# Adjustable matmul ordering and filler matmuls in the B-form projection routine `mm_b`, with a zero constant tile to feed them

A Trainium2 kernel in Tile, reviewed for correctness before it was run.

## The reference

~~~python
import math
import jax, jax.numpy as jnp
from jax import lax
import numpy as np
D_MODEL = 2048
BATCH = 1
SEQ = 256
DEPTH = 1
ALPHA = (2.0 * DEPTH) ** 0.25
BETA = (8.0 * DEPTH) ** -0.25
LN_EPS = 1e-5
RMS_EPS = 1e-5
SSD_D_INNER = 2 * D_MODEL
SSD_HEAD_DIM = 64
SSD_N_HEADS = SSD_D_INNER // SSD_HEAD_DIM
SSD_N_GROUPS = 8
SSD_HEADS_PER_GROUP = SSD_N_HEADS // SSD_N_GROUPS
SSD_D_STATE = 128
SSD_CONV_W = 4
SSD_CONV_DIM = SSD_D_INNER + 2 * SSD_N_GROUPS * SSD_D_STATE
SSD_CHUNK = 128
GLA_N_HEADS = 4
GLA_D_KEY = D_MODEL // 2
GLA_D_VALUE = D_MODEL
GLA_HEAD_K = GLA_D_KEY // GLA_N_HEADS
GLA_HEAD_V = GLA_D_VALUE // GLA_N_HEADS
GLA_GATE_RANK = 16
GLA_GATE_NORMALIZER = 16.0
GLA_CHUNK = 64
D_FF = 4 * D_MODEL
IN_SPLIT_SIZES = (SSD_D_INNER, SSD_CONV_DIM, SSD_N_HEADS, GLA_D_KEY, GLA_D_KEY, GLA_D_VALUE, GLA_D_VALUE, GLA_GATE_RANK, D_MODEL, D_MODEL)
D_IN_PROJ = SSD_D_INNER + SSD_CONV_DIM + SSD_N_HEADS + 2 * GLA_D_KEY + 2 * GLA_D_VALUE + GLA_GATE_RANK + 2 * D_MODEL
kernel_name = 'hybrid_ssd_gla_deepnorm'
def _split_cols(a, sizes):
    idx = np.cumsum(np.array(sizes))[:-1].tolist()
    return jnp.split(a, idx, axis=-1)
def layer_norm(x, g, b):
    xf = x.astype(jnp.float32)
    mu = jnp.mean(xf, axis=-1, keepdims=True)
    xc = xf - mu
    var = jnp.mean(xc * xc, axis=-1, keepdims=True)
    y = xc * lax.rsqrt(var + LN_EPS) * g.astype(jnp.float32) + b.astype(jnp.float32)
    return y.astype(x.dtype)
def grouped_rms_norm(y, w, n_groups):
    shp = y.shape
    yf = y.astype(jnp.float32).reshape(shp[:-1] + (n_groups, shp[-1] // n_groups))
    yf = yf * lax.rsqrt(jnp.mean(yf * yf, axis=-1, keepdims=True) + RMS_EPS)
    return (yf.reshape(shp) * w.astype(jnp.float32)).astype(y.dtype)
def causal_depthwise_conv(u, w, b):
    out = lax.conv_general_dilated(
        u, w[:, None, :].astype(u.dtype), window_strides=(1,),
        padding=[(SSD_CONV_W - 1, 0)], dimension_numbers=('NWC', 'WIO', 'NWC'),
        feature_group_count=u.shape[-1])
    return out + b.astype(u.dtype)
def ssd_chunked(xh, dt, A, Bm, Cm):
    Bsz, L = xh.shape[0], xh.shape[1]
    Q = SSD_CHUNK
    nc = L // Q
    G, Hg, P, N = SSD_N_GROUPS, SSD_HEADS_PER_GROUP, SSD_HEAD_DIM, SSD_D_STATE
    x = xh.reshape(Bsz, nc, Q, G, Hg, P)
    dtc = dt.reshape(Bsz, nc, Q, G, Hg)
    Bc = Bm.reshape(Bsz, nc, Q, G, N)
    Cc = Cm.reshape(Bsz, nc, Q, G, N)
    a_cs = jnp.cumsum(dtc * A.reshape(G, Hg), axis=2)
    xdt = x * dtc[..., None]
    mask = jnp.tril(jnp.ones((Q, Q), dtype=bool))[:, :, None, None]
    seg = a_cs[:, :, :, None] - a_cs[:, :, None, :]
    decay = jnp.exp(jnp.where(mask, seg, -jnp.inf))
    cb = jnp.einsum('bcign,bcjgn->bcijg', Cc, Bc)
    y_diag = jnp.einsum('bcijgh,bcjghp->bcighp', cb[..., None] * decay, xdt)
    a_last = a_cs[:, :, -1]
    xw = xdt * jnp.exp(a_last[:, :, None] - a_cs)[..., None]
    states = jnp.einsum('bcjgn,bcjghp->bcghpn', Bc, xw)
    def step(carry, inp):
        st, al = inp
        new = carry * jnp.exp(al)[..., None, None] + st
        return new, carry
    init = jnp.zeros((Bsz, G, Hg, P, N), dtype=states.dtype)
    _, prev = lax.scan(step, init, (jnp.moveaxis(states, 1, 0), jnp.moveaxis(a_last, 1, 0)))
    prev = jnp.moveaxis(prev, 0, 1)
    y_off = jnp.einsum('bcign,bcghpn->bcighp', Cc, prev) * jnp.exp(a_cs)[..., None]
    return (y_diag + y_off).reshape(Bsz, L, SSD_N_HEADS, P)
def gla_chunked(q, k, v, gk):
    Bsz, L = q.shape[0], q.shape[1]
    C = GLA_CHUNK
    nc = L // C
    H, K, V = GLA_N_HEADS, GLA_HEAD_K, GLA_HEAD_V
    scale = K ** -0.5
    qc = q.reshape(Bsz, nc, C, H, K)
    kc = k.reshape(Bsz, nc, C, H, K)
    vc = v.reshape(Bsz, nc, C, H, V)
    G = jnp.cumsum(gk.reshape(Bsz, nc, C, H, K), axis=2)
    G_last = G[:, :, -1:]
    qg = qc * scale * jnp.exp(G)
    kg = kc * jnp.exp(-G)
    kd = kc * jnp.exp(G_last - G)
    att = jnp.einsum('bcihk,bcjhk->bchij', qg, kg)
    att = jnp.where(jnp.tril(jnp.ones((C, C), dtype=bool)), att, 0.0)
    o_intra = jnp.einsum('bchij,bcjhv->bcihv', att, vc)
    def step(S, inp):
        q_i, k_i, v_i, d_i = inp
        o = jnp.einsum('bihk,bhkv->bihv', q_i, S)
        S = S * d_i[..., None] + jnp.einsum('bjhk,bjhv->bhkv', k_i, v_i)
        return S, o
    init = jnp.zeros((Bsz, H, K, V), dtype=q.dtype)
    xs = (jnp.moveaxis(qg, 1, 0), jnp.moveaxis(kd, 1, 0), jnp.moveaxis(vc, 1, 0),
          jnp.moveaxis(jnp.exp(G_last[:, :, 0]), 1, 0))
    _, o_inter = lax.scan(step, init, xs)
    o_inter = jnp.moveaxis(o_inter, 0, 1)
    return (o_intra + o_inter).reshape(Bsz, L, H, V)
def hybrid_mixer(h, w_in, ssd_conv_w, ssd_conv_b, ssd_dt_bias, ssd_A_log, ssd_D, ssd_norm_w,
                 gla_gk_w, gla_gk_b, gla_norm_w, w_ssd_branch, w_gla_branch, gate_bias, w_out):
    f32 = jnp.float32
    Bsz, L, _ = h.shape
    proj = h @ w_in
    z, xbc, dt_raw, q, k, v, g, gk_lr, gate_ssd, gate_gla = _split_cols(proj, IN_SPLIT_SIZES)
    xbc = jax.nn.silu(causal_depthwise_conv(xbc, ssd_conv_w, ssd_conv_b))
    xs, Bm, Cm = _split_cols(xbc, (SSD_D_INNER, SSD_N_GROUPS * SSD_D_STATE, SSD_N_GROUPS * SSD_D_STATE))
    xh = xs.reshape(Bsz, L, SSD_N_HEADS, SSD_HEAD_DIM).astype(f32)
    dt = jax.nn.softplus(dt_raw.astype(f32) + ssd_dt_bias.astype(f32))
    A = -jnp.exp(ssd_A_log.astype(f32))
    y = ssd_chunked(xh, dt, A,
                    Bm.reshape(Bsz, L, SSD_N_GROUPS, SSD_D_STATE).astype(f32),
                    Cm.reshape(Bsz, L, SSD_N_GROUPS, SSD_D_STATE).astype(f32))
    y = y + ssd_D.astype(f32)[:, None] * xh
    y = y.reshape(Bsz, L, SSD_D_INNER).astype(h.dtype)
    y = grouped_rms_norm(y * jax.nn.silu(z), ssd_norm_w, SSD_N_GROUPS)
    gk = jax.nn.log_sigmoid((gk_lr @ gla_gk_w + gla_gk_b).astype(f32)) / GLA_GATE_NORMALIZER
    o = gla_chunked(q.reshape(Bsz, L, GLA_N_HEADS, GLA_HEAD_K).astype(f32),
                    k.reshape(Bsz, L, GLA_N_HEADS, GLA_HEAD_K).astype(f32),
                    v.reshape(Bsz, L, GLA_N_HEADS, GLA_HEAD_V).astype(f32),
                    gk.reshape(Bsz, L, GLA_N_HEADS, GLA_HEAD_K))
    o = grouped_rms_norm(o.astype(h.dtype), gla_norm_w, 1) * jax.nn.silu(g).reshape(Bsz, L, GLA_N_HEADS, GLA_HEAD_V)
    o = o.reshape(Bsz, L, GLA_D_VALUE)
    branch_ssd = y @ w_ssd_branch
    branch_gla = o @ w_gla_branch
    merged = (jax.nn.sigmoid(gate_ssd + gate_bias[0]) * branch_ssd
              + jax.nn.sigmoid(gate_gla + gate_bias[1]) * branch_gla)
    return merged @ w_out
def squared_relu_mlp(h, w_up, w_down):
    return jnp.square(jax.nn.relu(h @ w_up)) @ w_down
def setup_inputs(seed: int = 0) -> dict:
    key = jax.random.key(seed)
    ks = jax.random.split(key, 21)
    nrm = jax.random.normal
    H = SSD_N_HEADS
    x = nrm(ks[0], (BATCH, SEQ, D_MODEL), jnp.float32)
    w_in = nrm(ks[1], (DEPTH, D_MODEL, D_IN_PROJ), jnp.float32) * D_MODEL ** -0.5
    ssd_conv_w = nrm(ks[2], (DEPTH, SSD_CONV_W, SSD_CONV_DIM), jnp.float32) * SSD_CONV_W ** -0.5
    ssd_conv_b = 0.02 * nrm(ks[3], (DEPTH, SSD_CONV_DIM), jnp.float32)
    dt0 = jnp.exp(jax.random.uniform(ks[4], (DEPTH, H), jnp.float32, minval=math.log(1e-3), maxval=math.log(1e-1)))
    ssd_dt_bias = dt0 + jnp.log(-jnp.expm1(-dt0))
    ssd_A_log = jnp.log(jax.random.uniform(ks[5], (DEPTH, H), jnp.float32, minval=1.0, maxval=16.0))
    ssd_D = 1.0 + 0.1 * nrm(ks[6], (DEPTH, H), jnp.float32)
    ssd_norm_w = 1.0 + 0.02 * nrm(ks[7], (DEPTH, SSD_D_INNER), jnp.float32)
    gla_gk_w = nrm(ks[8], (DEPTH, GLA_GATE_RANK, GLA_D_KEY), jnp.float32) * GLA_GATE_RANK ** -0.5
    gla_gk_b = 0.02 * nrm(ks[9], (DEPTH, GLA_D_KEY), jnp.float32)
    gla_norm_w = 1.0 + 0.02 * nrm(ks[10], (DEPTH, GLA_HEAD_V), jnp.float32)
    w_ssd_branch = nrm(ks[11], (DEPTH, SSD_D_INNER, D_MODEL), jnp.float32) * SSD_D_INNER ** -0.5
    w_gla_branch = nrm(ks[12], (DEPTH, GLA_D_VALUE, D_MODEL), jnp.float32) * GLA_D_VALUE ** -0.5
    gate_bias = 0.02 * nrm(ks[13], (DEPTH, 2, D_MODEL), jnp.float32)
    w_out = nrm(ks[14], (DEPTH, D_MODEL, D_MODEL), jnp.float32) * (D_MODEL ** -0.5 * BETA)
    ln1_g = 1.0 + 0.02 * nrm(ks[15], (DEPTH, D_MODEL), jnp.float32)
    ln1_b = 0.02 * nrm(ks[16], (DEPTH, D_MODEL), jnp.float32)
    w_up = nrm(ks[17], (DEPTH, D_MODEL, D_FF), jnp.float32) * D_MODEL ** -0.5
    w_down = nrm(ks[18], (DEPTH, D_FF, D_MODEL), jnp.float32) * (D_FF ** -0.5 * BETA)
    ln2_g = 1.0 + 0.02 * nrm(ks[19], (DEPTH, D_MODEL), jnp.float32)
    ln2_b = 0.02 * nrm(ks[20], (DEPTH, D_MODEL), jnp.float32)
    return {'x': x, 'w_in': w_in, 'ssd_conv_w': ssd_conv_w, 'ssd_conv_b': ssd_conv_b,
            'ssd_dt_bias': ssd_dt_bias, 'ssd_A_log': ssd_A_log, 'ssd_D': ssd_D, 'ssd_norm_w': ssd_norm_w,
            'gla_gk_w': gla_gk_w, 'gla_gk_b': gla_gk_b, 'gla_norm_w': gla_norm_w,
            'w_ssd_branch': w_ssd_branch, 'w_gla_branch': w_gla_branch, 'gate_bias': gate_bias,
            'w_out': w_out, 'ln1_g': ln1_g, 'ln1_b': ln1_b, 'w_up': w_up, 'w_down': w_down,
            'ln2_g': ln2_g, 'ln2_b': ln2_b}
def reference(x, w_in, ssd_conv_w, ssd_conv_b, ssd_dt_bias, ssd_A_log, ssd_D, ssd_norm_w,
              gla_gk_w, gla_gk_b, gla_norm_w, w_ssd_branch, w_gla_branch, gate_bias,
              w_out, ln1_g, ln1_b, w_up, w_down, ln2_g, ln2_b):
    for l in range(DEPTH):
        mix = hybrid_mixer(x, w_in[l], ssd_conv_w[l], ssd_conv_b[l], ssd_dt_bias[l], ssd_A_log[l],
                           ssd_D[l], ssd_norm_w[l], gla_gk_w[l], gla_gk_b[l], gla_norm_w[l],
                           w_ssd_branch[l], w_gla_branch[l], gate_bias[l], w_out[l])
        x = layer_norm(ALPHA * x + mix, ln1_g[l], ln1_b[l])
        x = layer_norm(ALPHA * x + squared_relu_mlp(x, w_up[l], w_down[l]), ln2_g[l], ln2_b[l])
    return x
_first_inputs = setup_inputs
def setup_inputs(seed=0):
    import zlib
    import numpy as np
    out = dict(_first_inputs(seed))
    spreads = {}
    factors = {'ssd_conv_b': 7.584,
     'ssd_norm_w': 27.322,
     'gla_gk_w': 3.492,
     'gla_gk_b': 22.771,
     'gla_norm_w': 43.863,
     'gate_bias': 8.0,
     'ln1_b': 2.786,
     'ln2_g': 8.54,
     'ln2_b': 8.38}
    for name, (base, spread) in spreads.items():
        noise = np.random.default_rng([zlib.crc32(name.encode()), seed]).standard_normal(out[name].shape)
        drawn = base * np.exp(spread * noise) if base else spread * noise
        out[name] = __import__('jax').numpy.asarray(drawn.astype(out[name].dtype))
    for name, factor in factors.items():
        out[name] = (out[name] * factor).astype(out[name].dtype)
    return out
_narrow_inputs = setup_inputs
def setup_inputs(seed=0):
    out = dict(_narrow_inputs(seed))
    wider = {'ssd_norm_w': 4.26, 'gla_norm_w': 4.28, 'ln2_g': 3.29, 'ln2_b': 3.29}
    for name, times in wider.items():
        mean = out[name].mean()
        out[name] = (mean + times * (out[name] - mean)).astype(out[name].dtype)
    return out
_drawn_inputs = setup_inputs
def setup_inputs(seed=0):
    import zlib
    import numpy as np
    out = dict(_drawn_inputs(seed))
    spreads = {}
    factors = {}
    for name, (base, spread) in spreads.items():
        noise = np.random.default_rng([zlib.crc32(name.encode()), seed]).standard_normal(out[name].shape)
        drawn = base * np.exp(spread * noise) if base else spread * noise
        out[name] = __import__('jax').numpy.asarray(drawn.astype(out[name].dtype))
    for name, factor in factors.items():
        out[name] = (out[name] * factor).astype(out[name].dtype)
    return out
~~~

## The kernel before

This version passed the check below.

~~~python
from collections import deque
from contextlib import ExitStack
import numpy as np
import concourse.bass as bass
import concourse.tile as tile
from concourse import mybir
from concourse.masks import make_identity
from concourse._compat import with_exitstack
F32 = mybir.dt.float32
F32R = mybir.dt.float32r
AF = mybir.ActivationFunctionType
ALU = mybir.AluOpType
PSUM = bass.MemoryType.PSUM
DRAM = bass.MemoryType.DRAM
P = 128
T = 256
D = 2048
KT = D // P
ALPHA = 2.0 ** 0.25
EPS = 1e-5
NG = 8
NH = 4
NF_G = 6
NF_S = 7
C_Z, C_XS, C_B, C_C, C_DT = 0, 4096, 8192, 9216, 10240
C_Q, C_K, C_V, C_G, C_LR = 10304, 11328, 12352, 14400, 16448
C_GS, C_GG = 16464, 18512
K_CW, K_CB, K_SN, K_GN, K_GKB, K_GB, K_L1G, K_L1B, K_DTB, K_AL, K_END = (
    0, 192, 240, 272, 276, 284, 316, 332, 348, 349, 350)
def weight_plan():
    plan = []
    for h in range(NH):
        if h == 0:
            for i in range(4):
                plan += [("A", "w_in", 512 * i, c) for c in (C_V, C_G)]
                if i == 1:
                    plan.append(("S", "w_in", 0, 0))
        else:
            for c in (C_V, C_G):
                plan += [("A", "w_in", 512 * i, c + h * 512) for i in range(4)]
        for c in (C_Q, C_K):
            plan += [("B", "w_in", 0, c + h * 256 + i * P) for i in range(2)]
    plan += [("B", "w_in", 0, C_GG + f * P) for f in range(NF_G)]
    for f in range(KT):
        plan.append(("B", "w_gla_branch", 0, f * P))
        if f + NF_G < KT:
            plan.append(("B", "w_in", 0, C_GG + (f + NF_G) * P))
    for g in range(NG):
        plan += [("B", "w_in", 0, C_XS + g * 512 + i * P) for i in range(4)]
        plan += [("B", "w_in", 0, C_B + g * P), ("B", "w_in", 0, C_C + g * P)]
        plan += [("A", "w_in", 512 * i, C_Z + g * 512) for i in range(4)]
    plan += [("B", "w_in", 0, C_GS + f * P) for f in range(NF_S)]
    for f in range(KT):
        plan += [("B", "w_ssd_branch", r, f * P) for r in (0, 2048)]
        if f + NF_S < KT:
            plan.append(("B", "w_in", 0, C_GS + (f + NF_S) * P))
    for n in range(4):
        plan += [("R" if n == 3 else "A", "w_out", 512 * i, n * 512) for i in range(4)]
    def up(g):
        head = [("R", "w_up", 512 * i, 0) for i in range(4)] if g == 0 else []
        return head + [("B", "w_up", 0, g * 2048 + f * P) for f in range(len(head), 16)]
    def down(g):
        return [("R" if g == 3 and n == 3 else "A", "w_down", g * 2048 + 512 * i, n * 512)
                for n in range(4) for i in range(4)]
    plan += up(0) + up(1) + down(0) + up(2) + down(1) + up(3) + down(2) + down(3)
    return plan
class Stream:
    def __init__(self, tc, ctx, ws, plan):
        self.nc = tc.nc
        self.ws = ws
        self.plan = plan
        self.raw_pool = ctx.enter_context(tc.tile_pool(name="wraw", bufs=3))
        self.spl_pool = ctx.enter_context(tc.tile_pool(name="wspl", bufs=3))
        self.raws = deque()
        self.resident = None
        self.before = {}
        self.n_raw = 0
        self.halves = deque()
        self.n_half = 0
        self.pos = 0
    def _load(self):
        if self.n_raw < len(self.plan):
            if self.n_raw in self.before:
                self.before[self.n_raw]()
            t = self.raw_pool.tile([P, 2048], F32, name="wr", tag="wr")
            self.nc.sync.dma_start(t, self.ws[self.n_raw])
            self.raws.append(t)
            self.n_raw += 1
    def start(self, between):
        t = self.raw_pool.tile([P, 2048], F32, name="wr", tag="wr")
        for i in range(4):
            q = slice(i * 512, (i + 1) * 512)
            self.nc.sync.dma_start(t[:, q], self.ws[0, :, q])
            between(i)
        self.raws.append(t)
        self.n_raw = 1
        self._load()
        self._load()
    def split_first(self, i):
        if i % 2 == 0:
            hi = self.spl_pool.tile([P, 1024], F32R, name="whi", tag="whi")
            lo = self.spl_pool.tile([P, 1024], F32R, name="wlo", tag="wlo")
            self.halves.append((hi, lo))
            self.n_half += 1
        hi, lo = self.halves[-1]
        q = slice(i % 2 * 512, i % 2 * 512 + 512)
        raw = self.raws[0][:, i * 512:(i + 1) * 512]
        self._two(hi[:, q], lo[:, q], raw)
        if i == 3:
            self.raws.popleft()
    def _two(self, hi, lo, raw):
        self.nc.scalar.copy(hi, raw)
        self.nc.vector.tensor_tensor(lo, raw, hi.bitcast(F32), ALU.subtract)
    def _split(self):
        u, s = divmod(self.n_half, 2)
        while self.n_raw <= u + 2 and self.n_raw < len(self.plan):
            self._load()
        raw = self.raws[0][:, s * 1024:(s + 1) * 1024]
        if self.plan[u][0] == "R":
            hi, lo = self.resident(self.plan[u][1], self.plan[u][2] // 256 % 8 + s)
        else:
            hi = self.spl_pool.tile([P, 1024], F32R, name="whi", tag="whi")
            lo = self.spl_pool.tile([P, 1024], F32R, name="wlo", tag="wlo")
        self._two(hi, lo, raw)
        self.halves.append((hi, lo))
        self.n_half += 1
        if s == 1:
            self.raws.popleft()
    def ahead(self, n):
        while len(self.halves) < n and self.n_half < 2 * len(self.plan):
            self._split()
    def half(self):
        self.ahead(3)
        return self.halves.popleft()
    def expect(self, form, mat, row, col):
        assert self.plan[self.pos] == (form, mat, row, col), (self.plan[self.pos], form, mat, row, col)
        self.pos += 1
@with_exitstack
def hybrid_layer(ctx, tc, ws, xT, x, cst, gkw, dpar, lnp, out):
    nc = tc.nc
    V, S, G, PE = nc.vector, nc.scalar, nc.gpsimd, nc.tensor
    cp = ctx.enter_context(tc.tile_pool(name="const", bufs=1))
    big = ctx.enter_context(tc.tile_pool(name="big", bufs=1))
    psm = ctx.enter_context(tc.tile_pool(name="psm", bufs=4, space=PSUM))
    pss = ctx.enter_context(tc.tile_pool(name="pss", bufs=4, space=PSUM))
    bsum = ctx.enter_context(tc.tile_pool(name="bsum", bufs=3))
    dr = ctx.enter_context(tc.tile_pool(name="dr", bufs=1, space=DRAM))
    st = Stream(tc, ctx, ws, weight_plan())
    def mtile():
        return psm.tile([P, 512], F32, name="mm", tag="mm")
    def stile():
        return pss.tile([P, 512], F32, name="sd", tag="sd")
    warm = cp.tile([P, P], F32, name="warm")
    V.memset(warm, 1.0)
    warm_act = cp.tile([P, 1], F32, name="warm_act")
    S.copy(warm_act, warm[:, 0:1])
    ps0 = stile()
    for _ in range(10):
        PE.matmul(ps0[:, 0:P], warm, warm, start=True, stop=True)
    ident = cp.tile([P, P], F32, name="ident")
    make_identity(nc, ident)
    tril = cp.tile([P, P], F32, name="tril")
    G.memset(tril, 1.0)
    G.affine_select(out=tril, in_=tril, pattern=[[1, P]], compare_op=ALU.is_ge,
                    fill=0.0, base=0, channel_multiplier=-1)
    nhalf = cp.tile([P, 1], F32, name="nhalf")
    G.memset(nhalf, -0.5)
    one = cp.tile([P, 1], F32, name="one")
    G.memset(one, 1.0)
    mask64 = cp.tile([P, 4, 64], F32, name="mask64")
    G.memset(mask64, 1.0)
    G.memset(mask64[:, :, 0:1], 0.0)
    mask128 = cp.tile([64, 2, 128], F32, name="mask128")
    G.memset(mask128, 1.0)
    G.memset(mask128[:, :, 0:1], 0.0)
    def kcol(i, rows=P):
        return K[0:rows, i:i + 1]
    side = deque()
    def run_side(n):
        while n > 0 and side:
            try:
                if next(side[0]) == "blocked":
                    return
                n -= 1
            except StopIteration:
                side.popleft()
    def drain(gen=None):
        while side and (gen is None or gen in side):
            run_side(1)
    STEPS = 2
    def mm_b(form, mat, col, acts, steps=STEPS, bank=None):
        ps = (bank or mtile)()
        n = len(acts)
        for r, act in enumerate(acts):
            st.expect(form, mat, r * 2048, col)
            for s in range(2):
                hi, lo = st.half()
                hi = hi.rearrange("p (k c) -> p k c", k=8)
                lo = lo.rearrange("p (k c) -> p k c", k=8)
                for k in range(8):
                    kt = s * 8 + k
                    a = act(kt)
                    first = r == 0 and kt == 0
                    last = r == n - 1 and kt == 15
                    PE.matmul(ps, hi[:, k], a.rearrange("p s t -> p (s t)"), start=first, stop=False)
                    PE.matmul(ps[:, T:], lo[:, k], a[:, 0], start=False, stop=last)
                run_side(steps)
        y = bsum.tile([P, T], F32, name="bsum", tag="bsum")
        S.copy(y, ps[:, T:])
        V.tensor_tensor(y, ps[:, 0:T], y, ALU.add)
        return y
    def a_unit(ps, mat, row, col, u, act, steps=STEPS):
        st.expect("A", mat, row + u * 512, col)
        for s in range(2):
            hi, lo = st.half()
            hi = hi.rearrange("p (k c) -> p k c", k=2)
            lo = lo.rearrange("p (k c) -> p k c", k=2)
            for k in range(2):
                kt = u * 4 + s * 2 + k
                a = act(kt)
                ah, al = a[:, 0], a[:, 1]
                for t in range(2):
                    tt = slice(t * P, (t + 1) * P)
                    PE.matmul(ps[t], ah[:, tt], hi[:, k], start=kt == 0, stop=False)
                    PE.matmul(ps[t], ah[:, tt], lo[:, k], start=False, stop=False)
                    PE.matmul(ps[t], al[:, tt], hi[:, k], start=False, stop=kt == 15)
            run_side(steps)
    def mm_a(mat, row, col, act, steps=STEPS):
        ps = [mtile(), mtile()]
        for u in range(4):
            a_unit(ps, mat, row, col, u, act, steps)
        return ps
    def mm_r(mat, row, col, act, after, steps=STEPS):
        kept = []
        for t in range(2):
            ps = mtile()
            tt = slice(t * P, (t + 1) * P)
            for i in range(8):
                if t == 0:
                    if i % 2 == 0:
                        st.expect("R", mat, row + i * 256, col)
                    kept.append(st.half())
                hi, lo = (a.rearrange("p (k c) -> p k c", k=2) for a in kept[i])
                for k in range(2):
                    kt = 2 * i + k
                    a = act(kt)
                    ah, al = a[:, 0], a[:, 1]
                    PE.matmul(ps, ah[:, tt], hi[:, k], start=kt == 0, stop=False)
                    PE.matmul(ps, ah[:, tt], lo[:, k], start=False, stop=False)
                    PE.matmul(ps, al[:, tt], hi[:, k], start=False, stop=kt == 15)
                if t == 1:
                    st.ahead(min(i, 4))
                run_side(steps)
            after(t, ps)
    def rstd_of(pool, ss, scale):
        v = pool.tile([P, 1], F32, name="rv", tag="rv", bufs=2)
        r = pool.tile([P, 1], F32, name="rr", tag="rr", bufs=2)
        V.tensor_scalar(v, ss, scale, EPS, ALU.mult, ALU.add)
        G.tensor_tensor(r, v, nhalf, ALU.pow)
        return r
    xs = big.tile([P, KT, 2, T], F32R, name="act", tag="act")
    def xact(kt):
        return xs[:, kt]
    K = cp.tile([P, K_END], F32, name="K")
    Dbc = cp.tile([P, 64], F32, name="Dbc")
    ysplit = ctx.enter_context(tc.tile_pool(name="ysplit", bufs=8))
    def ypair():
        return ysplit.tile([P, 4, 2, T], F32R, name="ys", tag="ys")
    def resident(mat, i):
        if mat == "w_down" and i >= 4:
            if i == 4:
                last.append(big.tile([P, KT, 2, T], F32R, name="act", tag="act"))
            a = last[0][:, 4 * (i - 4):4 * (i - 3)]
        else:
            a = ypair()
        a = a.rearrange("p k s t -> p (k s t)")
        return a[:, 0:1024], a[:, 1024:2048]
    last = []
    st.resident = resident
    def yact(tiles):
        def f(kt):
            return tiles[kt // 4][:, kt % 4]
        return f
    acs_dram = dr.tile([64, T], F32, name="acs_dram")
    mg_dram = [dr.tile([P, T], F32, name=f"mg_dram{f}") for f in range(KT)]
    tokp = cp.tile([P, 6, 64], F32, name="tokp")
    def side_dt(dtT, pool):
        y = dtT
        e = pool.tile([64, T], F32, name="dt_e")
        r = pool.tile([64, T], F32, name="dt_r")
        s2 = pool.tile([64, T], F32, name="dt_s2")
        p = pool.tile([64, T], F32, name="dt_p")
        nA = pool.tile([64, 1], F32, name="dt_nA")
        S.activation(e, y, AF.Abs)
        S.activation(e, e, AF.Exp, scale=-1.0)
        S.activation(nA, kcol(K_AL, 64), AF.Exp)
        V.tensor_scalar(r, e, 2.0, None, ALU.add)
        yield
        V.reciprocal(r, r)
        yield
        V.tensor_tensor(r, r, e, ALU.mult)
        yield
        V.tensor_tensor(s2, r, r, ALU.mult)
        V.tensor_scalar(p, s2, 1.0 / 17.0, None, ALU.mult)
        yield
        for k in range(7, 0, -1):
            V.scalar_tensor_tensor(p, p, 1.0 / (2 * k + 1), s2, ALU.add, ALU.mult)
            yield
        V.scalar_tensor_tensor(p, p, 1.0, r, ALU.add, ALU.mult)
        yield
        V.tensor_scalar(y, y, 0.0, None, ALU.max)
        yield
        V.scalar_tensor_tensor(y, p, 2.0, y, ALU.mult, ALU.add)
        yield
        V.tensor_scalar(p, y, nA, -1.0, ALU.mult, ALU.mult)
        yield
        V.tensor_tensor_scan(e, mask128.rearrange("p c i -> p (c i)"), p, 0.0, ALU.mult, ALU.add)
        nc.scalar.dma_start(acs_dram, e)
        yield
        S.activation(s2[:, 0:P], e[:, 0:P], AF.Exp, scale=-1.0, bias=e[:, P - 1:P])
        S.activation(s2[:, P:T], e[:, P:T], AF.Exp)
        V.tensor_tensor(s2[:, 0:P], s2[:, 0:P], y[:, 0:P], ALU.mult)
        yield
        ps = stile()
        for i, src in enumerate((y[:, 0:P], y[:, P:T], e[:, 0:P], e[:, P:T], s2[:, 0:P], s2[:, P:T])):
            PE.transpose(ps[:, i * 64:(i + 1) * 64], src, ident[0:64, 0:64])
        S.copy(tokp, ps[:, 0:384].rearrange("p (a b) -> p a b", a=6))
        yield
    with tc.tile_pool(name="gla", bufs=1) as gp:
        ga_scope = ExitStack()
        ga = ga_scope.enter_context(tc.tile_pool(name="gla_in", bufs=1, side="right"))
        gkw_sb = ga.tile([16, 1024], F32, name="gkw_sb")
        lrT = ga.tile([16, T], F32, name="lrT")
        dtT = ga.tile([64, T], F32, name="dtT")
        Gs = gp.tile([P, 8, T], F32, name="Gs")
        att = gp.tile([P, 3, P], F32, name="att")
        xp_scope = ExitStack()
        xp = xp_scope.enter_context(tc.tile_pool(name="xin", bufs=1, side="right"))
        xr = {}
        def load_x(*parts):
            for i in parts:
                xr[i] = xp.tile([P, 2, T], F32, name="xr", tag="xr", bufs=4)
                nc.sync.dma_start(xr[i], xT[:, 2 * i:2 * i + 2])
        def split_x(i):
            d = xs[:, 2 * i:2 * i + 2]
            S.copy(d[:, :, 0], xr[i])
            V.tensor_tensor(d[:, :, 1], xr[i], d[:, :, 0].bitcast(F32), ALU.subtract)
        def side_x():
            for i in range(2, 8):
                split_x(i)
                if i < 6:
                    load_x(i + 2)
                yield
        load_x(0)
        st.before[2] = lambda: load_x(2, 3)
        st.start(lambda i: load_x(1) if i == 1 else None)
        split_x(0)
        st.split_first(0)
        st.split_first(1)
        split_x(1)
        st.split_first(2)
        st.split_first(3)
        nc.scalar.dma_start(K, cst)
        nc.scalar.dma_start(Dbc, dpar.broadcast_to([P, 64]))
        nc.scalar.dma_start(gkw_sb, gkw)
        side.append(side_x())
        decayed = []
        def side_gk(dec):
            yb = ga.tile([P, 8, T], F32, name="yb")
            for f2 in range(4):
                ps = stile()
                for j in range(2):
                    f = f2 * 2 + j
                    PE.matmul(ps[:, j * T:(j + 1) * T], gkw_sb[:, f * P:(f + 1) * P], lrT, start=True, stop=True)
                    S.activation(yb[:, f], ps[:, j * T:(j + 1) * T], AF.Identity, bias=kcol(K_GKB + f))
                yield
            for f in range(0, 8, 2):
                S.activation(Gs[:, f:f + 2], yb[:, f:f + 2], AF.Abs)
                S.activation(Gs[:, f:f + 2], Gs[:, f:f + 2], AF.Exp, scale=-1.0)
                yield
            for f in range(0, 8, 2):
                S.activation(Gs[:, f:f + 2], Gs[:, f:f + 2], AF.Ln, bias=one)
                yield
            for f in range(0, 8, 2):
                V.scalar_tensor_tensor(yb[:, f:f + 2], yb[:, f:f + 2], 0.0, Gs[:, f:f + 2], ALU.min, ALU.subtract)
                for j in range(f, f + 2):
                    V.tensor_tensor_scan(Gs[:, j], mask64.rearrange("p c i -> p (c i)"), yb[:, j],
                                         0.0, ALU.mult, ALU.add)
                    yield
                if f == 0:
                    yield from side_decay(0, *dec)
                    decayed.append(1)
        def side_gla(qg, kg, kd, vt, sg, eG, ot):
            for t in range(2):
                tt = slice(t * P, (t + 1) * P)
                ps = stile()
                for kt in range(2):
                    PE.matmul(ps[:, 0:P], kg[:, kt, tt], qg[:, kt, tt], start=kt == 0, stop=kt == 1)
                for kt in range(2):
                    PE.matmul(ps[0:64, P:P + 64], kd[:, kt, t * P:t * P + 64], qg[:, kt, t * P + 64:(t + 1) * P],
                              start=kt == 0, stop=kt == 1)
                S.copy(att[:, t], ps[:, 0:P])
                S.copy(att[0:64, t, 64:P], ps[0:64, P:P + 64])
                G.affine_select(out=att[:, t], in_=att[:, t], pattern=[[1, P]],
                                compare_op=ALU.is_ge, fill=0.0, base=0, channel_multiplier=-1)
                yield
            for kt in range(2):
                V.tensor_scalar(kd[:, kt, 0:64], kd[:, kt, 0:64], eG[:, kt, 127:128], None, ALU.mult)
                V.tensor_scalar(qg[:, kt, 192:256], qg[:, kt, 192:256], eG[:, kt, 191:192], None, ALU.mult)
            yield
            ps = stile()
            for kt in range(2):
                PE.matmul(ps[:, 0:P], kd[:, kt, 0:P], qg[:, kt, P:T], start=kt == 0, stop=kt == 1)
            S.copy(att[:, 2], ps[:, 0:P])
            yield
            for t in range(2):
                po = stile()
                PE.matmul(po, att[:, t], vt[:, t], start=True, stop=t == 0)
                if t == 1:
                    PE.matmul(po, att[:, 2], vt[:, 0], start=False, stop=True)
                yield
                ss = gp.tile([P, 1], F32, name="gss", bufs=2)
                S.activation(kd.rearrange("p a b -> p (a b)"), po, AF.Square, accum_out=ss)
                r = rstd_of(gp, ss, 1.0 / 512.0)
                V.scalar_tensor_tensor(sg[:, t], po, r, sg[:, t], ALU.mult, ALU.mult)
                yield
            for v2 in range(2):
                ps = stile()
                for j in range(2):
                    for t in range(2):
                        c = j * T + t * P
                        f = (v2 * 2 + j) * P
                        PE.transpose(ps[:, c:c + P], sg[:, t, f:f + P], ident)
                yield
                for j in range(2):
                    f = v2 * 2 + j
                    pj = ps[:, j * T:(j + 1) * T]
                    S.activation(ot[:, f, 0], pj, AF.Copy, scale=kcol(K_GN + f))
                    V.scalar_tensor_tensor(ot[:, f, 1], pj, kcol(K_GN + f), ot[:, f, 0].bitcast(F32),
                                           ALU.mult, ALU.subtract)
                    yield
        def decay_tiles():
            return [gp.tile([P, 2, T], F32, name=n, tag=n) for n in ("eG", "kg", "kd", "qg")]
        def side_decay(h, eG, kg, kd, qg):
            Gh = Gs[:, 2 * h:2 * h + 2]
            S.activation(eG, Gh, AF.Exp, scale=1.0 / 16.0)
            yield
            S.activation(kg, Gh, AF.Exp, scale=-1.0 / 16.0)
            yield
            Gc = Gh.rearrange("p f (c i) -> p (f c) i", c=4)
            V.tensor_tensor(kd.rearrange("p f (c i) -> p (f c) i", c=4),
                            Gc[:, :, 63:64].broadcast_to([P, 8, 64]), Gc, ALU.subtract)
            S.activation(kd, kd, AF.Exp, scale=1.0 / 16.0)
            yield
        otiles = []
        for h in range(NH):
            if h == 0:
                psv, psg = [mtile(), mtile()], [mtile(), mtile()]
                for u in range(4):
                    a_unit(psv, "w_in", 0, C_V, u, xact)
                    a_unit(psg, "w_in", 0, C_G, u, xact)
                    if u == 1:
                        ps = mm_b("S", "w_in", 0, [xact], bank=stile)
                        S.activation(dtT, ps[0:64], AF.Identity, bias=kcol(K_DTB, 64))
                        S.copy(lrT, ps[64:80])
                        drain()
                        xp_scope.close()
                        dec = decay_tiles()
                        side.append(side_gk(dec))
                        side.append(side_dt(dtT, ga))
            else:
                psv = mm_a("w_in", 0, C_V + h * 512, xact)
            if h > 0:
                drain()
            if h == 1:
                ga_scope.close()
            vt = gp.tile([P, 2, 512], F32, name="vt")
            for t in range(2):
                S.copy(vt[:, t], psv[t])
            if h > 0:
                dec = decay_tiles()
                side.append(side_decay(h, *dec))
            eG, kg, kd, qg = dec
            sg = gp.tile([P, 2, 512], F32, name="sg")
            if h > 0:
                psg = mm_a("w_in", 0, C_G + h * 512, xact)
            for t in range(2):
                S.activation(sg[:, t], psg[t], AF.Silu)
            if h > 0:
                drain()
            while not decayed:
                run_side(1)
            for i in range(2):
                ps = mm_b("B", "w_in", C_Q + h * 256 + i * P, [xact])
                V.scalar_tensor_tensor(qg[:, i], ps, 1.0 / 16.0, eG[:, i], ALU.mult, ALU.mult)
            for i in range(2):
                ps = mm_b("B", "w_in", C_K + h * 256 + i * P, [xact])
                V.tensor_tensor(kg[:, i], ps, kg[:, i], ALU.mult)
                V.tensor_tensor(kd[:, i], ps, kd[:, i], ALU.mult)
            ot = ypair()
            otiles.append(ot)
            side.append(side_gla(qg, kg, kd, vt, sg, eG, ot))
        with tc.tile_pool(name="gb", bufs=1, side="right") as bp:
            sgr = [None] * KT
            def gate(f, c0, kb):
                sgr[f] = bp.tile([P, T], F32, name="sgr", tag="sgr", bufs=NF_G + 1)
                ps = mm_b("B", "w_in", c0 + f * P, [xact])
                S.activation(sgr[f], ps, AF.Sigmoid, bias=kcol(kb + f))
            for f in range(NF_G):
                gate(f, C_GG, K_GB + 16)
            drain()
            for f in range(KT):
                ps = mm_b("B", "w_gla_branch", f * P, [yact(otiles)])
                m = bp.tile([P, T], F32, name="mgt", tag="mgt", bufs=2)
                V.tensor_tensor(m, ps, sgr[f], ALU.mult)
                nc.scalar.dma_start(mg_dram[f], m)
                if f + NF_G < KT:
                    gate(f + NF_G, C_GG, K_GB + 16)
    ssd_scope = ExitStack()
    sp = ssd_scope.enter_context(tc.tile_pool(name="ssd", bufs=1))
    def side_ssd(g, u, sz, yt, ready):
        abc = sp.tile([P, 8, T], F32, name="abc")
        nc.scalar.dma_start(
            abc.rearrange("p h t -> p (h t)"),
            acs_dram[g * 8:(g + 1) * 8].rearrange("(o h) t -> o (h t)", o=1).broadcast_to([P, 8 * T]))
        S.activation(u[:, 3:6], u[:, 3:6], AF.Silu)
        S.activation(u[:, 0:3], u[:, 0:3], AF.Silu)
        yield
        BT, CT = u[:, 4], u[:, 5]
        ps = stile()
        for c in range(2):
            cc = slice(c * P, (c + 1) * P)
            PE.matmul(ps[:, cc], BT[:, cc], CT[:, cc], start=True, stop=True)
        PE.transpose(ps[:, 2 * P:3 * P], BT[:, 0:P], ident)
        cbm = sp.tile([P, 2, P], F32, name="cbm")
        Bt = sp.tile([P, P], F32, name="Bt")
        V.tensor_tensor(cbm, ps[:, 0:2 * P].rearrange("p (c i) -> p c i", c=2),
                        tril[:, None, :].broadcast_to([P, 2, P]), ALU.mult)
        S.copy(Bt, ps[:, 2 * P:3 * P])
        yield
        hs = slice(g * 8, (g + 1) * 8)
        def hb(ap):
            return ap[:, hs, None].broadcast_to([P, 8, 64])
        ys = []
        prev = sp.tile([P, 512], F32, name="prev")
        for c in range(2):
            cc = slice(c * P, (c + 1) * P)
            ps = stile()
            for f in range(4):
                PE.transpose(ps[:, f * P:(f + 1) * P], u[:, f, cc], ident)
            psh = ps.rearrange("p (h e) -> p h e", h=8)
            yield
            xdt = sp.tile([P, 8, 64], F32, name="xdt")
            yD = sp.tile([P, 8, 64], F32, name="yD", bufs=2)
            V.tensor_tensor(xdt, psh, hb(tokp[:, c]), ALU.mult)
            if c == 0:
                xw = sp.tile([P, 8, 64], F32, name="xw", tag="xw")
                V.tensor_tensor(xw, psh, hb(tokp[:, 4]), ALU.mult)
            yield
            V.tensor_tensor(yD, psh, hb(Dbc), ALU.mult)
            yield
            M = sp.tile([P, 8, P], F32, name="M", bufs=2)
            for h in range(8):
                V.tensor_scalar(M[:, h], abc[:, h, cc], tokp[:, 2 + c, g * 8 + h:g * 8 + h + 1], 0.0,
                                ALU.subtract, ALU.min)
                if h == 3:
                    S.activation(M[:, 0:4], M[:, 0:4], AF.Exp)
                    yield
            S.activation(M[:, 4:8], M[:, 4:8], AF.Exp)
            yield
            for q in range(2):
                V.tensor_tensor(M[:, 4 * q:4 * q + 4], M[:, 4 * q:4 * q + 4],
                                cbm[:, c:c + 1].broadcast_to([P, 4, P]), ALU.mult)
                yield
            if c == 0:
                ps = stile()
                PE.matmul(ps, Bt, xw.rearrange("p h e -> p (h e)"), start=True, stop=True)
                S.copy(prev, ps)
                yield
            else:
                ps = stile()
                PE.matmul(ps, CT[:, cc], prev, start=True, stop=True)
                yo = sp.tile([P, 8, 64], F32, name="yo", tag="xw")
                V.tensor_tensor(yo, ps.rearrange("p (h e) -> p h e", h=8), hb(tokp[:, 5]), ALU.mult)
                V.tensor_tensor(yD, yD, yo, ALU.add)
                yield
            py = stile()
            for h in range(8):
                PE.matmul(py[:, h * 64:(h + 1) * 64], M[:, h], xdt[:, h], start=True, stop=True)
            yield
            yf = yD.rearrange("p h e -> p (h e)")
            V.tensor_tensor(yf, yf, py, ALU.add)
            ys.append(yf)
            yield
        while not ready:
            yield "blocked"
        for c in range(2):
            y = ys[c]
            V.tensor_tensor(y, y, sz[:, c], ALU.mult)
            ss = sp.tile([P, 1], F32, name="sss", bufs=2)
            S.activation(sz[:, c], y, AF.Square, accum_out=ss)
            r = rstd_of(sp, ss, 1.0 / 512.0)
            S.activation(y, y, AF.Copy, scale=r)
            yield
        for v2 in range(2):
            ps = stile()
            for j in range(2):
                for c in range(2):
                    f = (v2 * 2 + j) * P
                    o = j * T + c * P
                    PE.transpose(ps[:, o:o + P], ys[c][:, f:f + P], ident)
            yield
            for j in range(2):
                f = v2 * 2 + j
                w = kcol(K_SN + g * 4 + f)
                pj = ps[:, j * T:(j + 1) * T]
                S.activation(yt[:, f, 0], pj, AF.Copy, scale=w)
                V.scalar_tensor_tensor(yt[:, f, 1], pj, w, yt[:, f, 0].bitcast(F32), ALU.mult, ALU.subtract)
                yield
    ytiles = []
    for g in range(NG):
        u = sp.tile([P, 6, T], F32, name="u", bufs=2)
        for i in range(6):
            col = C_XS + g * 512 + i * P if i < 4 else (C_B if i == 4 else C_C) + g * P
            ft = g * 4 + i if i < 4 else 32 + (i - 4) * 8 + g
            ps = mm_b("B", "w_in", col, [xact])
            S.activation(u[:, i], ps, AF.Identity, scale=kcol(K_CW + ft * 4 + 3), bias=kcol(K_CB + ft))
            for j in range(1, 4):
                V.scalar_tensor_tensor(u[:, i, j:T], ps[:, 0:T - j], kcol(K_CW + ft * 4 + 3 - j),
                                       u[:, i, j:T], ALU.mult, ALU.add)
        yt = ypair()
        ytiles.append(yt)
        drain()
        sz = sp.tile([P, 2, 512], F32, name="sz")
        ready = []
        side.append(side_ssd(g, u, sz, yt, ready))
        ps = mm_a("w_in", 0, C_Z + g * 512, xact)
        for t in range(2):
            S.activation(sz[:, t], ps[t], AF.Silu)
        ready.append(1)
    with tc.tile_pool(name="sgate", bufs=1, side="right") as bp:
        sgr = [None] * KT
        mgl = [None] * KT
        def gate(f, c0, kb):
            sgr[f] = bp.tile([P, T], F32, name="sgr", tag="sgr", bufs=NF_S + 1)
            ps = mm_b("B", "w_in", c0 + f * P, [xact])
            S.activation(sgr[f], ps, AF.Sigmoid, bias=kcol(kb + f))
        for f in range(NF_S):
            gate(f, C_GS, K_GB)
        drain()
        ssd_scope.close()
        merged_scope = ExitStack()
        mp = merged_scope.enter_context(tc.tile_pool(name="merged", bufs=1))
        ms = mp.tile([P, KT, 2, T], F32R, name="ms")
        def mgload(f):
            if f < KT:
                mgl[f] = bp.tile([P, T], F32, name="mgl", tag="mgl", bufs=2)
                nc.scalar.dma_start(mgl[f], mg_dram[f])
        mgload(0)
        for f in range(KT):
            mgload(f + 1)
            ps = mm_b("B", "w_ssd_branch", f * P, [yact(ytiles[0:4]), yact(ytiles[4:8])])
            V.tensor_tensor(sgr[f], ps, sgr[f], ALU.mult)
            V.tensor_tensor(sgr[f], sgr[f], mgl[f], ALU.add)
            S.copy(ms[:, f, 0], sgr[f])
            V.tensor_tensor(ms[:, f, 1], sgr[f], ms[:, f, 0].bitcast(F32), ALU.subtract)
            if f + NF_S < KT:
                gate(f + NF_S, C_GS, K_GB)
    lp = ctx.enter_context(tc.tile_pool(name="ln", bufs=1, side="right"))
    acc = lp.tile([P, 2, D], F32, name="acc")
    for t in range(2):
        nc.scalar.dma_start(acc[:, t], x[t * P:(t + 1) * P])
    def mact(kt):
        return ms[:, kt]
    def aggregate(stats):
        mv = lp.tile([P, 2], F32, name="mv", tag="mv", bufs=2)
        V.bn_aggr(mv, stats)
        r = rstd_of(lp, mv[:, 1:2], 1.0)
        nm = lp.tile([P, 1], F32, name="nm", tag="nm", bufs=2)
        V.scalar_tensor_tensor(nm, mv[:, 0:1], -1.0, r, ALU.mult, ALU.mult)
        return mv, r, nm
    stats = lp.tile([P, 2, 4, 6], F32, name="stats")
    def wout_out(t, n, ps):
        nn = slice(n * 512, (n + 1) * 512)
        V.scalar_tensor_tensor(acc[:, t, nn], acc[:, t, nn], ALPHA, ps, ALU.mult, ALU.add)
        V.bn_stats(stats[:, t, n], acc[:, t, nn])
    for n in range(3):
        ps = mm_a("w_out", 0, n * 512, mact)
        for t in range(2):
            wout_out(t, n, ps[t])
    hs = big.tile([P, KT, 2, T], F32R, name="act", tag="act")
    def side_ln1(t):
        mv, r, nm = aggregate(stats[:, t])
        yield
        for n in range(4):
            nn = slice(n * 512, (n + 1) * 512)
            S.activation(acc[:, t, nn], acc[:, t, nn], AF.Identity, scale=r, bias=nm)
            ps = stile()
            for j in range(4):
                f = n * 4 + j
                PE.transpose(ps[:, j * P:(j + 1) * P], acc[:, t, f * P:(f + 1) * P], ident)
            yield
            hf = lp.tile([P, 512], F32, name="hf", tag="hf", bufs=2).rearrange("p (a b) -> p a b", a=4)
            for j in range(4):
                f = n * 4 + j
                pj = ps[:, j * P:(j + 1) * P]
                if j % 2 == 0:
                    V.tensor_scalar(hf[:, j], pj, kcol(K_L1G + f), kcol(K_L1B + f), ALU.mult, ALU.add)
                else:
                    S.activation(hf[:, j], pj, AF.Identity, scale=kcol(K_L1G + f), bias=kcol(K_L1B + f))
            yield
            d = hs[:, n * 4:n * 4 + 4, :, t * P:(t + 1) * P]
            S.copy(d[:, :, 0], hf)
            V.tensor_tensor(d[:, :, 1], hf, d[:, :, 0].bitcast(F32), ALU.subtract)
            yield
    def wout_last(t, ps):
        wout_out(t, 3, ps)
        side.append(side_ln1(t))
    mm_r("w_out", 0, 3 * 512, mact, wout_last, steps=1)
    drain()
    def hact(kt):
        return hs[:, kt]
    utiles = {g: [] for g in range(4)}
    r0 = []
    def up_first(t, ps):
        if t == 0:
            drain()
            merged_scope.close()
        r0.append(lp.tile([P, 512], F32, name="hf", tag="hf", bufs=2))
        S.activation(r0[t], ps, AF.Relu)
        V.tensor_tensor(r0[t], r0[t], r0[t], ALU.mult)
        if t == 0:
            return
        utiles[0].append(ypair())
        a = utiles[0][0]
        for j in range(4):
            ps = stile()
            for tt in range(2):
                PE.transpose(ps[:, tt * P:(tt + 1) * P], r0[tt][:, j * P:(j + 1) * P], ident)
            S.copy(a[:, j, 0], ps[:, :T])
            V.tensor_tensor(a[:, j, 1], ps[:, :T], a[:, j, 0].bitcast(F32), ALU.subtract)
    mm_r("w_up", 0, 0, hact, up_first, steps=2)
    lq = ctx.enter_context(tc.tile_pool(name="lq", bufs=1))
    def side_resid():
        for n in range(4):
            nn = slice(n * 512, (n + 1) * 512)
            gb = lq.tile([P, 2, 512], F32, name="gb", tag="gb", bufs=2)
            for j in range(2):
                nc.scalar.dma_start(gb[:, j], lnp[j:j + 1, nn].broadcast_to([P, 512]))
            yield
            for t in range(2):
                V.scalar_tensor_tensor(acc[:, t, nn], acc[:, t, nn], ALPHA, gb[:, 0], ALU.mult, ALU.mult)
                yield
                V.scalar_tensor_tensor(acc[:, t, nn], gb[:, 1], ALPHA, acc[:, t, nn], ALU.mult, ALU.add)
                yield
    side.append(side_resid())
    def up(g):
        for f in range(4 if g == 0 else 0, 16):
            if f % 4 == 0:
                utiles[g].append(ypair())
            ps = mm_b("B", "w_up", g * 2048 + f * P, [hact], steps=1)
            uu = lq.tile([P, T], F32, name="uu", tag="uu", bufs=2)
            V.scalar_tensor_tensor(uu, ps, 0.0, ps, ALU.max, ALU.mult)
            a = utiles[g][f // 4][:, f % 4]
            S.copy(a[:, 0], uu)
            V.tensor_tensor(a[:, 1], uu, a[:, 0].bitcast(F32), ALU.subtract)
    stats2 = lp.tile([P, 2, 4, 6], F32, name="stats2")
    def down_out(g, n, t, ps):
        nn = slice(n * 512, (n + 1) * 512)
        V.tensor_tensor(acc[:, t, nn], acc[:, t, nn], ps, ALU.add)
        if g == 3:
            V.bn_stats(stats2[:, t, n], acc[:, t, nn])
    def down(g):
        for n in range(3 if g == 3 else 4):
            ps = mm_a("w_down", g * 2048, n * 512, yact(utiles[g]), steps=1)
            for t in range(2):
                down_out(g, n, t, ps[t])
    def out_dma(t, n):
        nn = slice(n * 512, (n + 1) * 512)
        nc.sync.dma_start(out[t * P:(t + 1) * P, nn], acc[:, t, nn])
    def side_ln2_first():
        mv, r, nm = aggregate(stats2[:, 0])
        yield
        for n in range(4):
            a = acc[:, 0, n * 512:(n + 1) * 512]
            S.activation(a, a, AF.Identity, scale=r, bias=nm)
            yield
            V.tensor_tensor(a, a, gb2[:, 0, n * 512:(n + 1) * 512], ALU.mult)
            yield
            V.tensor_tensor(a, a, gb2[:, 1, n * 512:(n + 1) * 512], ALU.add)
            out_dma(0, n)
            yield
        for n in range(3):
            a = acc[:, 1, n * 512:(n + 1) * 512]
            V.tensor_tensor(a, a, gb2[:, 0, n * 512:(n + 1) * 512], ALU.mult)
            yield
    def ln2_last():
        mv, r, nm = aggregate(stats2[:, 1])
        sh = [lq.tile([P, 512], F32, name=f"sh{n}") for n in range(3)]
        def blk(n):
            return (acc[:, 1, n * 512:(n + 1) * 512], gb2[:, 0, n * 512:(n + 1) * 512],
                    gb2[:, 1, n * 512:(n + 1) * 512])
        a0, g0, b0 = blk(0)
        a1, g1, b1 = blk(1)
        a2, g2, b2 = blk(2)
        a3, g3, b3 = blk(3)
        S.activation(sh[1], g1, AF.Copy, scale=nm)
        S.activation(a3, a3, AF.Identity, scale=r, bias=nm)
        S.activation(a2, a2, AF.Copy, scale=r)
        G.tensor_tensor(sh[1], sh[1], b1, ALU.add)
        G.tensor_tensor(a3, a3, g3, ALU.mult)
        V.scalar_tensor_tensor(sh[0], g0, nm, b0, ALU.mult, ALU.add)
        V.scalar_tensor_tensor(a0, a0, r, sh[0], ALU.mult, ALU.add)
        out_dma(1, 0)
        V.scalar_tensor_tensor(sh[2], g2, nm, b2, ALU.mult, ALU.add)
        V.tensor_tensor(a2, a2, sh[2], ALU.add)
        out_dma(1, 2)
        V.scalar_tensor_tensor(a1, a1, r, sh[1], ALU.mult, ALU.add)
        out_dma(1, 1)
        V.tensor_tensor(a3, a3, b3, ALU.add)
        out_dma(1, 3)
    up(0)
    up(1)
    drain()
    down(0)
    up(2)
    down(1)
    up(3)
    down(2)
    gb2 = lq.tile([P, 2, D], F32, name="gb2")
    for j in range(2):
        nc.scalar.dma_start(gb2[:, j], lnp[2 + j:3 + j].broadcast_to([P, D]))
    down(3)
    def down_last(t, ps):
        down_out(3, 3, t, ps)
        if t == 0:
            side.append(side_ln2_first())
        else:
            drain()
            ln2_last()
    mm_r("w_down", 3 * 2048, 3 * 512, yact(utiles[3]), down_last, steps=2)
    drain()
def pack(inputs):
    f = {k: np.asarray(v) for k, v in inputs.items()}
    x = f["x"][0]
    mats = {k: f[k][0] for k in ("w_in", "w_ssd_branch", "w_gla_branch", "w_out", "w_up", "w_down")}
    plan = weight_plan()
    ws = np.zeros((len(plan), P, 2048), np.float32)
    for i, (form, mat, row, col) in enumerate(plan):
        w = mats[mat]
        if form == "S":
            b = np.zeros((2048, P), np.float32)
            b[:, 0:64] = w[:, C_DT:C_DT + 64]
            b[:, 64:80] = w[:, C_LR:C_LR + 16]
            ws[i] = b.reshape(16, P, P).transpose(1, 0, 2).reshape(P, 2048)
        elif form == "B":
            b = w[row:row + 2048, col:col + P]
            ws[i] = b.reshape(16, P, P).transpose(1, 0, 2).reshape(P, 2048)
        else:
            b = w[row:row + 512, col:col + 512]
            ws[i] = b.reshape(4, P, 512).transpose(1, 0, 2).reshape(P, 2048)
    xT = np.ascontiguousarray(x.T.reshape(KT, P, T).transpose(1, 0, 2))
    cst = np.zeros((P, K_END), np.float32)
    cst[:, K_CW:K_CB] = f["ssd_conv_w"][0].reshape(4, 48, P).transpose(2, 1, 0).reshape(P, 192)
    cst[:, K_CB:K_SN] = f["ssd_conv_b"][0].reshape(48, P).T
    cst[:, K_SN:K_GN] = f["ssd_norm_w"][0].reshape(32, P).T
    cst[:, K_GN:K_GKB] = f["gla_norm_w"][0].reshape(4, P).T
    cst[:, K_GKB:K_GB] = f["gla_gk_b"][0].reshape(8, P).T
    cst[:, K_GB:K_L1G] = f["gate_bias"][0].reshape(32, P).T
    cst[:, K_L1G:K_L1B] = f["ln1_g"][0].reshape(16, P).T
    cst[:, K_L1B:K_DTB] = f["ln1_b"][0].reshape(16, P).T
    cst[0:64, K_DTB] = f["ssd_dt_bias"][0]
    cst[0:64, K_AL] = f["ssd_A_log"][0]
    lnp = np.stack([f[k][0] for k in ("ln1_g", "ln1_b", "ln2_g", "ln2_b")])
    return {"ws": ws, "xT": xT, "x": x, "cst": cst, "gkw": f["gla_gk_w"][0],
            "dpar": f["ssd_D"][0][None, :], "lnp": lnp}
def kernel(**inputs):
    import concourse.bacc as _bacc
    from concourse.bass_utils import run_bass_kernel_spmd as _run
    nc = _bacc.Bacc("TRN2", target_bir_lowering=False, num_devices=1)
    arrays, args = {}, []
    for name, a in pack(inputs).items():
        a = np.ascontiguousarray(a)
        arrays[f"in_{name}_dram"] = a
        args.append(nc.dram_tensor(f"in_{name}_dram", a.shape, mybir.dt.from_np(a.dtype), kind="ExternalInput").ap())
    args.append(nc.dram_tensor("out_0_dram", (T, D), F32, kind="ExternalOutput").ap())
    with tile.TileContext(nc) as tc:
        hybrid_layer(tc, *args)
    r = _run(nc, [arrays], core_ids=[0])
    return r.results[0]["out_0_dram"].reshape(1, T, D)
~~~

## The change

`mm_b` gains two knobs. `lead` issues a run of high-part matmuls before the matching low-part ones in the first weight half, so TensorE can start before the low-part split is ready. `spare` issues one filler matmul on a zero operand, into a scratch PSUM bank nothing reads, so TensorE has work at a boundary. The knobs are set to different values at the start of the Q projections, in the gate blocks and at the start of the up-projections, and the arithmetic is meant to stay the same.

~~~diff
--- before.py
+++ after.py
@@ -172,8 +172,10 @@
     G.memset(mask64[:, :, 0:1], 0.0)
     mask128 = cp.tile([64, 2, 128], F32, name="mask128")
     G.memset(mask128, 1.0)
     G.memset(mask128[:, :, 0:1], 0.0)
+    Gdead = cp.tile([P, 512], F32, name="Gdead")
+    G.memset(Gdead, 0.0)
     def kcol(i, rows=P):
         return K[0:rows, i:i + 1]
     side = deque()
     def run_side(n):
@@ -187,24 +189,29 @@
     def drain(gen=None):
         while side and (gen is None or gen in side):
             run_side(1)
     STEPS = 2
-    def mm_b(form, mat, col, acts, steps=STEPS, bank=None):
+    def mm_b(form, mat, col, acts, steps=STEPS, bank=None, lead=1, spare=0):
+        if spare:
+            dead = stile()
+            PE.matmul(dead[:, 0:spare], ident, Gdead[:, 0:spare], start=True, stop=True)
         ps = (bank or mtile)()
         n = len(acts)
         for r, act in enumerate(acts):
             st.expect(form, mat, r * 2048, col)
             for s in range(2):
                 hi, lo = st.half()
                 hi = hi.rearrange("p (k c) -> p k c", k=8)
                 lo = lo.rearrange("p (k c) -> p k c", k=8)
-                for k in range(8):
-                    kt = s * 8 + k
-                    a = act(kt)
-                    first = r == 0 and kt == 0
-                    last = r == n - 1 and kt == 15
-                    PE.matmul(ps, hi[:, k], a.rearrange("p s t -> p (s t)"), start=first, stop=False)
-                    PE.matmul(ps[:, T:], lo[:, k], a[:, 0], start=False, stop=last)
+                w = lead if s == 0 and r == 0 else 1
+                for k in range(0, 8, w):
+                    for i in range(k, k + w):
+                        kt = s * 8 + i
+                        PE.matmul(ps, hi[:, i], act(kt).rearrange("p s t -> p (s t)"),
+                                  start=r == 0 and kt == 0, stop=False)
+                    for i in range(k, k + w):
+                        kt = s * 8 + i
+                        PE.matmul(ps[:, T:], lo[:, i], act(kt)[:, 0], start=False, stop=r == n - 1 and kt == 15)
                 run_side(steps)
         y = bsum.tile([P, T], F32, name="bsum", tag="bsum")
         S.copy(y, ps[:, T:])
         V.tensor_tensor(y, ps[:, 0:T], y, ALU.add)
@@ -490,9 +497,10 @@
                 drain()
             while not decayed:
                 run_side(1)
             for i in range(2):
-                ps = mm_b("B", "w_in", C_Q + h * 256 + i * P, [xact])
+                ps = mm_b("B", "w_in", C_Q + h * 256 + i * P, [xact],
+                          lead=(2, 4, 8, 1)[h] if i == 0 else 1, spare=512 if h == 3 and i == 0 else 0)
                 V.scalar_tensor_tensor(qg[:, i], ps, 1.0 / 16.0, eG[:, i], ALU.mult, ALU.mult)
             for i in range(2):
                 ps = mm_b("B", "w_in", C_K + h * 256 + i * P, [xact])
                 V.tensor_tensor(kg[:, i], ps, kg[:, i], ALU.mult)
@@ -503,9 +511,9 @@
         with tc.tile_pool(name="gb", bufs=1, side="right") as bp:
             sgr = [None] * KT
             def gate(f, c0, kb):
                 sgr[f] = bp.tile([P, T], F32, name="sgr", tag="sgr", bufs=NF_G + 1)
-                ps = mm_b("B", "w_in", c0 + f * P, [xact])
+                ps = mm_b("B", "w_in", c0 + f * P, [xact], lead=8 if f == 0 else 1)
                 S.activation(sgr[f], ps, AF.Sigmoid, bias=kcol(kb + f))
             for f in range(NF_G):
                 gate(f, C_GG, K_GB + 16)
             drain()
@@ -642,9 +650,9 @@
         sgr = [None] * KT
         mgl = [None] * KT
         def gate(f, c0, kb):
             sgr[f] = bp.tile([P, T], F32, name="sgr", tag="sgr", bufs=NF_S + 1)
-            ps = mm_b("B", "w_in", c0 + f * P, [xact])
+            ps = mm_b("B", "w_in", c0 + f * P, [xact], spare=256 if f == NF_S - 1 else 0)
             S.activation(sgr[f], ps, AF.Sigmoid, bias=kcol(kb + f))
         for f in range(NF_S):
             gate(f, C_GS, K_GB)
         drain()
@@ -757,9 +765,10 @@
     def up(g):
         for f in range(4 if g == 0 else 0, 16):
             if f % 4 == 0:
                 utiles[g].append(ypair())
-            ps = mm_b("B", "w_up", g * 2048 + f * P, [hact], steps=1)
+            ps = mm_b("B", "w_up", g * 2048 + f * P, [hact], steps=1,
+                      lead=2 if g == 2 and f == 0 else 1, spare=512 if g == 3 and f == 0 else 0)
             uu = lq.tile([P, T], F32, name="uu", tag="uu", bufs=2)
             V.scalar_tensor_tensor(uu, ps, 0.0, ps, ALU.max, ALU.mult)
             a = utiles[g][f // 4][:, f % 4]
             S.copy(a[:, 0], uu)
~~~

## The check

The check is the build for the chip, then a run in the instruction-level simulator with its race detector on. The run must end, and the outputs must be finite and agree with the reference within bounds. The ways it can end:

A. it passes
B. a data race: two accesses to the same memory (SBUF, PSUM or DRAM) that nothing orders, a PSUM bank conflict among them
C. a semaphore race: a wait that different increments can meet, or an increment or clear that is not ordered with a wait and can change what the wait sees
D. deadlock or hang: instructions wait on each other for ever, whether the build finds the cycle, the simulator stops, or the run times out
E. NaN or inf turns up in an output or on the way
F. wrong values: finite, but they differ from the reference by more than the check allows
G. a read of memory that was never written or still holds another tile's data, or an access out of bounds
H. the build refuses the kernel: no space, an operand or instruction that the hardware rules do not allow, or a check of the builder such as low-precision accumulation
I. the chip stops the program with an error

## The review, before the run

**Accumulation order.** With `lead=w`, each group issues w `hi` matmuls over 512 columns, then w `lo` matmuls over `ps[:, T:]`. The only `start` is at `r==0 and kt==0`, still the first write to the bank. The only `stop` is on `lo` at `kt == 15`. That is in the second half, where `w` is 1. Every `lead` value (1, 2, 4, 8) divides 8, so no index is skipped or repeated. Only the fp32 summation order changes. Safe.

**Weight stream.** `st.half()` and `st.expect` are called as often and in the same order as before. `whi`/`wlo` have 3 slots, and both halves are traced before any consumer. Delaying `lo` reads behind eight `hi` matmuls adds no cycle, because the `lo` writes on VectorE do not wait on these matmuls. Safe.

**Filler matmul.** `dead` is a full-bank `stile()` with one TensorE writer and no reader, like the existing `ps0` warm-up. Its `start=True` clears only its own bank. `ident` [128,128] and `Gdead[:, 0:spare]` are both F32, and 512 columns is within one bank. `Gdead` is fully written by `G.memset(Gdead, 0.0)`, so there is no unwritten read.

**PSUM slots.** `pss` has 4.
- At h == 3 a `drain()` precedes the Q projection, so no side generator holds a tile.
- At `f == NF_S - 1` `side_ssd` for g = 7 may be active, but it holds at most one `stile` across a yield.
- At `up(3)` the side queue is empty.

No deadlock over slots.

**SBUF space.** This deserves the least trust. `Gdead = cp.tile([P, 512], F32, name="Gdead")` adds 2048 bytes per partition to `const`, a pool open for the whole kernel. The Trainium skill's SBUF page gives about 208 KiB usable per partition on trn2, which is 212,992 bytes.

Always-open pools, bytes per partition, small tiles rounded to 32:
- `const`: 6,880 before, 8,928 after
- `big`: 32,768
- `bsum`: 3 × 1,024 = 3,072
- `wraw`: 3 × 8,192 = 24,576
- `wspl`: 6 × 4,096 = 24,576
- `ysplit`: 8 × 8,192 = 65,536

The sum is 157,408 before and 159,456 after. That leaves 55,584 before and 53,536 after.

Phases on top:
- GLA: `gla` 26,304 + `gla_in` 18,464 + `xin` 8,192 = 52,960. It fits with 576 to spare.
- SSD with `sgate`: `ssd` is `abc` 8,192, `u` 12,288, `M` 8,192, `yD` 4,096, `sz` 4,096, `xdt`/`xw`/`prev` 6,144, `cbm` and `Bt` 1,536, and small tiles, about 44,736. `sgate` is opened while `ssd` is open and has 8 × 1,024 for `sgr` plus 2 × 1,024 for `mgl`, 10,240. The total is 54,976. It fitted before with 608 left and is now about 1,440 over.
- `merged` with `ln`: 32,768 + about 21,120 = 53,888, about 352 over.
- `ln` with `lq`: `gb` 8,192 + `uu` 2,048 + `gb2` 16,384 + three `sh` tiles 6,144 = 32,768, plus 21,120. That is again 53,888, about 352 over.

The SSD overflow depends on `sgate` reserving room for `mgl` while `ssd` is still open. The `ln` + `lq` overflow does not, because `lq`'s tags and all of `ln`'s coexist to the end. Even with no rounding it comes to 213,036, 44 bytes over. The old version sat within 608 bytes of the limit, and one more `sgr` buffer would not have fitted, so 2 KiB is more than the layout had.

The doubt is the exact limit, stated only as approximate. About 1.5 KiB more would let this build.

**Races and numerics.** TensorE order and Tile's tracking cover the new accesses. No existing tile changes reader or writer, and no values change beyond rounding.

Chances: A 23%, B 1%, C 0.5%, D 2%, E 0.5%, F 1%, G 1%, H 70%, I 1%.

Forecast: H.

## The result

The version was refused by the build.

~~~text
ValueError: Not enough space for pool "sgate" with 10 kb per partition, max_allocated=0 in MemoryType.SB. There was 8.4375 kb per partition left
  Pool allocated at kernel.py:649
  line 897, in kernel: hybrid_layer(tc, *args)
~~~

## The repair

A later version passed the same check. Against the failing version:

~~~diff
--- before.py
+++ after.py
@@ -173,8 +173,6 @@
     mask128 = cp.tile([64, 2, 128], F32, name="mask128")
     G.memset(mask128, 1.0)
     G.memset(mask128[:, :, 0:1], 0.0)
-    Gdead = cp.tile([P, 512], F32, name="Gdead")
-    G.memset(Gdead, 0.0)
     def kcol(i, rows=P):
         return K[0:rows, i:i + 1]
     side = deque()
@@ -193,7 +191,7 @@
     def mm_b(form, mat, col, acts, steps=STEPS, bank=None, lead=1, spare=0):
         if spare:
             dead = stile()
-            PE.matmul(dead[:, 0:spare], ident, Gdead[:, 0:spare], start=True, stop=True)
+            PE.matmul(dead[:, 0:spare], ident, acts[0](0).rearrange("p s t -> p (s t)").bitcast(F32)[:, 0:spare], start=True, stop=True)
         ps = (bank or mtile)()
         n = len(acts)
         for r, act in enumerate(acts):
~~~

## Which parts matter

Each of these was run through the same check:

- only the part of the repair at lines 196 to 196 (from `PE.matmul(dead[:, 0:spare], ident, Gdead[:, 0:spare], start=True, stop`) of the failing version: was refused by the build, as before

## Why

The cause is the new tile `Gdead = cp.tile([P, 512], F32, name="Gdead")`. It costs 512 × 4 = 2048 bytes per partition, in the pool `const`. That pool is entered on the kernel's `ctx`, so its bytes stay taken in every later phase.

The message names the phase that could not absorb them. Pool `sgate` asks for 10 kb: tag `sgr` has `NF_S + 1` = 8 slots of T × 4 = 1024 bytes, and tag `mgl` has 2 more. That is 10,240 bytes.

`sgate` is opened while pool `ssd` is still held, because `ssd_scope.close()` stands inside the `with` block, after the first seven gates. The pool's whole size must therefore fit beside `ssd`, `mgl` included, although `mgload` is first called only after the close.

The tool found 8.4375 kb, which is 8640 bytes, so the pool was 1.5625 kb (1600 bytes) short. Without `Gdead` there would have been 10.4375 kb. The earlier version thus fitted with 0.4375 kb (448 bytes) over, and a 2 kb constant could not be added.

The refusal concerns space alone. The message says nothing against the matmul order set by `lead` or the filler matmuls set by `spare`.

The repair has two parts:

- The deletion of `Gdead` and its `G.memset(Gdead, 0.0)` returns the 2048 bytes. This removes the fault. The memset itself costs no space; it goes because its tile goes.
- The rewritten `PE.matmul(dead[:, 0:spare], ...` takes its moving operand from `acts[0](0)`, an activation tile already in SBUF. One such slice is 2 × 256 = 512 fp32 values per partition, enough for the largest `spare`.

The partial run decides between them. With only the matmul line changed, the build was refused as before. The tile costs its space by being allocated, whether or not a matmul reads it.

The deletion alone was not run. By the code, the old matmul line would still name `Gdead` when a call with nonzero `spare` reached it, so the new line is what makes the deletion possible.

This is a cure. The filler still runs and its product in `dead` is still read by nobody, so the operand's values do not matter to the output. The new read is of data the same `mm_b` call reads for its real matmuls. The `lead` and `spare` knobs stay as they were, and the later version with them passes.

Three things are left open. The review's tile sums predict 8800 bytes left where the tool counted 8640, and nothing shown accounts for those 160 bytes. The build stopped at `sgate`, so whether `merged` with `ln`, or `ln` with `lq`, would also have been refused is not run. Fitting `Gdead` by shrinking another buffer, or by closing `ssd` before `sgate` opens, is also not run.

## On a chip

The build refuses the kernel, so no program from this version reaches a chip. The limit does stand for real memory: the Trainium skill's page "SBUF — State Buffer" gives trn2 224 KiB of active SRAM per partition, with about 208 KiB usable after the DMA-descriptor scratch. What a layout forced past that limit would do is not run.

## The review in hindsight

The review was right, and the step that decided it was adding up the pools open at the same time in each phase. It took `Gdead` as a cost in every phase, counted `sgate` as "8 × 1,024 for `sgr` plus 2 × 1,024 for `mgl`, 10,240", and saw that this had to fit beside `ssd`. The tool's 10 kb is the same figure.

Its shortfall of "about 1,440" compares with 1600 in the message, and its 608 bytes of earlier slack with 448. Nothing shown explains the 160-byte difference; the review had flagged the approximate limit as the doubt.

It treated the `ln` with `lq` overflow as the firmer of its cases, since that one does not hang on when `ssd` closes. The build stopped at `sgate` first, so that claim was neither confirmed nor refuted.

## What to carry to other kernels

When a change adds a tile to a pool that stays open for the whole kernel, add its bytes per partition to every phase and compare each with the space left, including pools whose lifetimes overlap only briefly. A pool's full size counts from the moment it opens, even for tags first used after a neighbouring pool closes. A filler operand whose product nobody reads may not need a tile of its own: check whether a tile of fitting shape and dtype is already written and still held at that point, since reading it adds no SBUF. Removing the reader of a tile frees nothing while its allocation stays.
